# A change to a kernel

A Trainium2 kernel in raw Bass. Each change is traced through the code before it is run; then its result is given, and at the end why.

## The inputs

From the reference program:

~~~python
D_MODEL = 1024
BATCH = 1
SEQ = 512
DEPTH = 1
ATTN_HEADS = 8
ATTN_KV_HEADS = 2
ATTN_HEAD_DIM = 64
Q_PER_KV = ATTN_HEADS // ATTN_KV_HEADS
WINDOW = 128
ATTN_BLOCK = WINDOW
ATTN_WIDTH = ATTN_HEADS * ATTN_HEAD_DIM
KV_WIDTH = ATTN_KV_HEADS * ATTN_HEAD_DIM
HGRN_HEADS = 4
HGRN_KEY_DIM = 128
HGRN_VAL_DIM = 128
HGRN_WIDTH = HGRN_HEADS * HGRN_VAL_DIM
HGRN_KEY_WIDTH = HGRN_HEADS * HGRN_KEY_DIM
HGRN_CHUNK = 32
MIX_WIDTH = ATTN_WIDTH + HGRN_WIDTH
IN_SPLITS = [ATTN_WIDTH, KV_WIDTH, KV_WIDTH, HGRN_KEY_WIDTH, HGRN_KEY_WIDTH, HGRN_WIDTH, HGRN_WIDTH]
IN_WIDTH = sum(IN_SPLITS)
N_GROUPS = 4
EXPERTS_PER_GROUP = 8
N_EXPERTS = N_GROUPS * EXPERTS_PER_GROUP
TOP_K = 2
EXPERT_FF = D_MODEL // 4
NORM_EPS = 1e-6
NEG_INF = -1e30
CTX_LEN = 256
GRID_W = 64
SGU_WIDTH = 1024
SGU_GROUPS = 8
SGU_GROUP_DIM = SGU_WIDTH // SGU_GROUPS
CHUNK = 128
TINY_DIM = 64
ATTN_BLOCK_2 = 128
ROPE_BASE = 10000.0
NA_HEADS = 16
NA_HEAD_DIM = 32
NA_WIDTH = NA_HEADS * NA_HEAD_DIM
def setup_inputs(seed=0):
    out = dict(first_inputs(seed))
    for name, value in second_inputs(seed + 1).items():
        if name != "x":
            out[name + "_2"] = value
    return out
def setup_inputs(seed=0):
    import zlib
    import numpy as np
    out = dict(_drawn_inputs(seed))
    spreads = {}
    factors = {'ln1_pre': 2.955,
     'ln1_post': 3.207,
     'ln2_post': 13.303,
     'attn_out_norm': 3.31,
     'hgrn_lb': 8.0,
     'hgrn_out_norm': 3.701,
     'b_router_group': 8.0,
     'b_router_expert': 3.698,
     'b_in_2': 15.474,
     'sgu_ln_b_2': 82.647,
     'na_rpb_2': 29.793,
     'attn_sinks': 8.0,
     'ctx_2': 25.84,
     'b_ada_2': 3.023,
     'sgu_ln_g_2': 9.554,
     'sgu_b_s_2': 9.303,
     'c_ctx_2': 6.795,
     'tiny_w_o_2': 3.37,
     'b_router_2': 3.001}
    for name, (base, spread) in spreads.items():
        noise = np.random.default_rng([zlib.crc32(name.encode()), seed]).standard_normal(out[name].shape)
        drawn = base * np.exp(spread * noise) if base else spread * noise
        out[name] = __import__('jax').numpy.asarray(drawn.astype(out[name].dtype))
    for name, factor in factors.items():
        out[name] = (out[name] * factor).astype(out[name].dtype)
    return out
~~~

## The kernel

This version passes the check below. Parts that the changes do not touch are left out, as marked.

~~~python
import concourse.bass as bass
from concourse import mybir
from contextlib import ExitStack
F32 = mybir.dt.float32
F32R = mybir.dt.float32r
I32 = mybir.dt.int32
U32 = mybir.dt.uint32
ALU = mybir.AluOpType
ACT = mybir.ActivationFunctionType
AXX = mybir.AxisListType.X
EPS = 1e-6
NEG = -1e30
class Queue:
    def __init__(self, sem):
        self.sem, self.items, self.n = sem, [], 0
    def do(self, fn, *toks):
        self.n += 1
        self.items.append((fn, tuple(flat(toks)), self.sem, 1))
        return (self.sem, self.n)
    def load(self, fn, sem, *toks):
        self.items.append((fn, tuple(flat(toks)), sem, 16))
    def last(self):
        return (self.sem, self.n)
    def emit(self, eng, seen):
        for fn, toks, sem, inc in self.items:
# ... lines 26 to 29 left out
            fn().then_inc(sem, inc)
class Loop:
    def __init__(self, queues, count, limit, toks, mark, read, soft, lazy, ahead):
# ... lines 33 to 36 left out
        self.queues, self.count, self.limit, self.toks = queues, count, limit, tuple(flat(toks))
        self.index = None
        self.per = {}
        for q in queues:
            for _, _, sem, inc in q.items:
                self.per[id(sem)] = (sem, self.per.get(id(sem), (sem, 0))[1] + inc)
    def emit(self, eng, which, seen):
# ... lines 44 to 50 left out
        for _, toks, _, _ in items:
# ... lines 52 to 58 left out
        if items:
            with eng.If(n > 0):
                with eng.Fori(0, n) as i:
# ... lines 62 to 68 left out
                    for fn, toks, sem, inc in items:
# ... lines 70 to 75 left out
                        fn().then_inc(sem, inc)
# ... lines 77 to 90 left out
        self.ap, self.free = ap[:, :], None
# ... lines 92 to 94 left out
    def next(self):
        self.i += 1
        return self.banks[(self.i - 1) % len(self.banks)]
def build(nc, a, out):
    ctx = ExitStack()
    with ctx:
        def sem(name):
            return ctx.enter_context(nc.semaphore(name))
        phases = []
        def queues(tag):
            qs = [Queue(sem(f"s_{n}{tag}")) for n in ("pe", "act", "dve", "pool")] + [Queue(None)]
            return qs
        PE, AC, DV, PO, SP = queues("")
        phases.append([PE, AC, DV, PO, SP])
        pe, act, dve, pool, sp = nc.tensor, nc.scalar, nc.vector, nc.gpsimd, nc.sync
        def snap():
            return [q.last() for q in (PE, AC, DV, PO) if q.n]
# ... lines 112 to 114 left out
        psum = [Bank(ctx.enter_context(nc.psum_tensor(f"ps{i}", [128, 512], F32))) for i in range(8)]
# ... lines 116 to 122 left out
        def tensor_at(name, n, dt, word):
            return nc.alloc_sbuf_tensor_at(name, [128, n], dt, offset=A_AT + 4 * word)[:, :]
        def cut(ap, k):
            return ap.rearrange("p (a b) -> p a b", a=k)
        NS = 6
        ring = [mem(2048) for _ in range(NS)]
        ringsem = [sem(f"s_ring{i}") for i in range(NS + 6)]
        freed = [None] * (NS + 6)
        uses = [0] * (NS + 6)
        turn = list(range(NS))
        def stream(src, n=2048):
# ... lines 134 to 137 left out
            SP.load(lambda: sp.dma_start(dst, src), ringsem[i], freed[i])
# ... lines 139 to 144 left out
        def group(name, pairs):
            s = sem(name)
# ... lines 147 to 149 left out
        X = mem(4096)
        HT_AT = top[0]
        HT = mem(4096)
        ACC_AT = top[0]
        ACC = mem(4096)
        SCR_AT = top[0]
        SCR = mem(4096)
        GA = mem(1024)
# ... lines 158 to 160 left out
        ident = mem(128)
# ... lines 162 to 172 left out
        MOD1 = mem(48)
# ... lines 174 to 180 left out
        eidx = mem(65)
        iota128 = mem(128)
        W2 = mem(256)
        ones = mem(128)
        LOW = top[0]
        x3, ht3, acc3, scr3 = (cut(v, n) for v, n in ((X, 4), (HT, 8), (ACC, 4), (SCR, 4)))
        s_x = sem("s_xin")
# ... lines 188 to 194 left out
        def mm(pairs, outap, toks, start=True, stop=True, check=False):
# ... lines 196 to 201 left out
        def bc(ap, shape):
            return ap.broadcast_to(shape)
        allb = Turn(psum)
# ... lines 205 to 214 left out
        def mod_pair(layer, sec, half):
            src, MOD, bias, width = mod_of[layer]
# ... lines 217 to 250 left out
        def spread(layer, sec, G, toks):
            _, MOD, _, width = mod_of[layer]
            for c in range(8):
                col = MOD[:, (sec * 8 + c) * width:(sec * 8 + c) * width + 1]
                dd = DV.do(lambda c=c, col=col: dve.tensor_scalar(G[:, c * 128:(c + 1) * 128], ident, col, None, ALU.mult),
                           d_mod[layer, sec], toks)
            for half in range(2):
                b = allb.next()
                g = G[:, half * 512:(half + 1) * 512]
                d = mm([(ones, g)], b.ap, [dd, rowsem, b.free])
                b.free = last = DV.do(lambda g=g, b=b: dve.tensor_copy(g, b.ap), d)
            return last
        def row(name, k=128):
            return a[name].partition_broadcast(k)
        def rstd(ss, r, n, width, toks):
            d = DV.do(lambda: dve.tensor_scalar(r, ss, 1.0 / width, EPS, ALU.mult, ALU.add), *toks)
# ... lines 267 to 275 stand in the diff
            d = sumsq([xv[:, t, :] for t in range(nt)], xn[:, 0, :], ss, toks)
            d = rstd(ss, r, nt, 1024, [d])
            ds = [DV.do(lambda t=t: dve.tensor_scalar(xn[:, t, :], xv[:, t, :], r[:, t:t + 1], None, ALU.mult), d)
                  for t in range(nt)]
            for k in range(8):
                b = allb.next()
                for t in range(nt):
                    d = PE.do(lambda k=k, t=t, b=b: pe.transpose(b.ap[:, t * 128:(t + 1) * 128],
                                                               xn[:, t, k * 128:(k + 1) * 128], ident),
                              ds, b.free, g0)
                b.free = d = DV.do(lambda k=k, b=b: dve.tensor_scalar(
                    dst[:, k, :], b.ap[:, 0:nt * 128], G[:, k:k + 1], S[:, k:k + 1], ALU.mult, ALU.add), d, ttoks)
            return d
        def transposes(srcs, dst, n, toks, eng=AC):
            ds = []
            for k in range(n):
                b = allb.next()
                for t in range(4):
                    d = PE.do(lambda k=k, t=t, b=b: pe.transpose(b.ap[:, t * 128:(t + 1) * 128], srcs(t, k), ident),
                              toks, b.free)
                if eng is AC:
                    b.free = AC.do(lambda k=k, b=b: act.activation(dst[:, k, :], b.ap, ACT.Copy), d)
# ... lines 298 to 301 left out
        rowsem = group("s_rows", [
# ... lines 303 to 310 left out
        G1 = mem(8)
        d_g = scale_cols(MOD1, 1, ln1p, G1, 1, 0, d_m1)
        LOW = top[0] = (top[0] + 15) // 16 * 16
        d_ht = norm_T(x3, 4, acc3, G1, MOD1[:, 0:8], ht3, [t_x], [d_g])
# ... lines 315 to 317 left out
        s_z = sem("s_z")
# ... lines 319 to 336 left out
        KD = cut(HT[:, 0:2048], 4)
# ... lines 338 to 345 left out
        def tokm(w, lhs, t, c0, c1, o, b, toks, bias=None):
# ... lines 347 to 365 left out
        b.free = d_k = AC.do(lambda b=b: act.activation(KT, b.ap, ACT.Copy), d)
# ... lines 367 to 369 left out
        freed[slot] = d
        b.free = d_v = DV.do(lambda b=b: dve.tensor_copy(V, cut(b.ap, 4)), d)
# ... lines 372 to 416 left out
        for n in range(4):
            P = PP[n % 2]
# ... lines 419 to 421 left out
            ds = []
# ... lines 423 to 434 left out
            d = DV.do(lambda: dve.tensor_tensor(mx, mx, sinks, ALU.max), d, rowsem)
            d2 = DV.do(lambda: dve.tensor_tensor(es, sinks, mx, ALU.subtract), d)
            d = DV.do(lambda P=P, k0=k0, kw=kw: dve.tensor_tensor(
                P[:, :, k0:256], P[:, :, k0:256], bc(mx.unsqueeze(2), [128, 8, kw]), ALU.subtract), d)
            d2 = AC.do(lambda: act.activation(es, es, ACT.Exp), d2)
            d = AC.do(lambda P=P, k0=k0: act.activation(P[:, :, k0:256], P[:, :, k0:256], ACT.Exp), d)
            d3 = DV.do(lambda P=P, k0=k0: dve.tensor_reduce(ls, P[:, :, k0:256], AXX, ALU.add), d)
            d3 = DV.do(lambda: dve.tensor_tensor(ls, ls, es, ALU.add), d3, d2)
# ... lines 443 to 480 left out
        DC = small[:, 104:168].rearrange("p (h n) -> p h n", h=4)
# ... lines 482 to 489 left out
        for h in range(4):
            db.append(DV.do(lambda h=h: dve.tensor_tensor_scan(B3[:, h, :], scanm, LG[:, h, :], 0.0, ALU.mult, ALU.add),
                            dk, rowsem, attn_done))
            d = AC.do(lambda h=h: act.activation(E3[:, h, :], B3[:, h, :], ACT.Exp), db[h])
            d2 = AC.do(lambda h=h: act.activation(KD[:, h, :], B3[:, h, :], ACT.Exp, scale=-1.0), db[h])
            dq.append(DV.do(lambda h=h: dve.tensor_tensor(QH[:, h, :], QH[:, h, :], E3[:, h, :], ALU.mult), d, d_sig))
            d3 = DV.do(lambda h=h: dve.tensor_copy(DC[:, h, :], E3[:, h, 31:512:32]), d)
# ... lines 497 to 515 left out
        d_a = []
        for t in range(4):
# ... lines 518 to 521 left out
            b.free = DV.do(lambda t=t, b=b: dve.copy_predicated(cut(at3[:, t, :], 4), hm, cut(b.ap, 4)), d, dz, rowsem)
            d_a.append(b.free)
        ST = [cut(LG.rearrange("p a b -> p (a b)")[:, i * 512:(i + 1) * 512], 4) for i in range(3)]
# ... lines 525 to 531 left out
        for t in range(4):
# ... lines 533 to 536 left out
            for j in range(4):
# ... lines 538 to 546 left out
                if n:
                    S = ST[n % 2]
# ... lines 549 to 552 left out
                if n < 15:
                    S2 = ST[(n + 1) % 2]
# ... lines 555 to 565 left out
        for t in range(4):
            hv = cut(acc3[:, t, 512:1024], 4)
            junk = E3[:, t, :]
# ... lines 569 to 579 left out
        allb = Turn(psum)
# ... lines 581 to 584 left out
        s_lp = sem("s_lp")
        LP = LBR
        lpn = [0]
        def post_row(GA, name, d_ga, dst, toks):
            AC.load(lambda: act.dma_start(dst, row(name)), s_lp, toks)
# ... lines 590 to 592 left out
        mixT = transposes(lambda t, k: acc3[:, t, k * 128:(k + 1) * 128], ht3, 8, [hg_done])
        def proj_rows(src, nb, lhs, dsts, toks, fin):
            ds = []
            for i in range(nb):
                slot, w, t = stream(src[i])
                w = cut(w, 8)
                for tp in range(2):
                    b = allb.next()
                    for tt in range(2):
                        d = tokm(w, lhs, 2 * tp + tt, 0, 256, b.ap[:, tt * 256:(tt + 1) * 256], b, [t, toks])
                    b.free = fin(i, tp, b, d)
                    ds.append(b.free)
                freed[slot] = d
            return ds
        d = proj_rows(a["wout1"], 4, ht3, None, mixT, lambda i, tp, b, d: DV.do(
            lambda: dve.tensor_copy(scr3[:, 2 * tp:2 * tp + 2, i * 256:(i + 1) * 256], cut(b.ap, 2)), d, hg_done))
        def add_normed(src, GA, toks, g):
# ... lines 610 to 624 stand in the diff
                d = mm([(ht3[:, k, t * 128:(t + 1) * 128], cut(wr, 8)[:, k, :]) for k in range(8)],
# ... lines 626 to 631 stand in the diff
        gx = cut(take(32), 4)
        gi = cut(take(32).bitcast(U32), 4)
        gf = take(4)
        goh = cut(take(16), 4)
        gsum, gw = take(4), take(4)
        es8 = cut(take(32), 4)
        e8 = cut(take(32), 4)
        ei = cut(take(32).bitcast(U32), 4)
        ef = cut(take(8), 4)
        ez, eq = cut(take(32), 4), take(4)
        ew = cut(take(8), 4)
        es_ = take(4)
        we = cut(take(32), 4)
        w1o = cut(take(32), 4)
        we1 = cut(take(32), 4)
        b, d = router(wr1, 36, br1, lg, d_ht)
# ... lines 648 to 653 stand in the diff
            d2 = DV.do(lambda t=t: dve.max_index(gi[:, t, :], gx[:, t, :], g8[:, t, :]), d2)
        d3 = DV.do(lambda: dve.tensor_copy(gf, gi[:, :, 0]), d2)
        d3 = DV.do(lambda: dve.tensor_tensor(goh, bc(iotas[:, 0:4].unsqueeze(1), [128, 4, 4]),
                                             bc(gf.unsqueeze(2), [128, 4, 4]), ALU.is_equal), d3)
        d = DV.do(lambda: dve.tensor_tensor(g8[:, :, 0:4], lg[:, :, 0:4], bc(gx[:, :, 0:1], [128, 4, 4]), ALU.subtract), d2)
        d = AC.do(lambda: act.activation(g8[:, :, 0:4], g8[:, :, 0:4], ACT.Exp), d)
        d = DV.do(lambda: dve.tensor_reduce(gsum, g8[:, :, 0:4], AXX, ALU.add), d)
        d_gw = DV.do(lambda: dve.reciprocal(gw, gsum), d)
        d = d3
        for g in range(4):
            dst = es8 if g == 0 else w1o
            d = DV.do(lambda g=g, dst=dst: dve.tensor_tensor(dst, lg[:, :, 4 + 8 * g:12 + 8 * g],
                                                           bc(goh[:, :, g:g + 1], [128, 4, 8]), ALU.mult), d)
            if g:
                d = DV.do(lambda: dve.tensor_tensor(es8, es8, w1o, ALU.add), d)
        for t in range(4):
            d2 = DV.do(lambda t=t: dve.max(e8[:, t, :], es8[:, t, :]), d)
            d2 = DV.do(lambda t=t: dve.max_index(ei[:, t, :], e8[:, t, :], es8[:, t, :]), d2)
        d_ef = DV.do(lambda: dve.tensor_copy(ef, ei[:, :, 0:2]), d2)
        d = DV.do(lambda: dve.tensor_tensor(ez, e8, bc(e8[:, :, 0:1], [128, 4, 8]), ALU.subtract), d2)
# ... lines 674 to 676 left out
        d = DV.do(lambda: dve.tensor_tensor(ew, ez[:, :, 0:2], bc(eq.unsqueeze(2), [128, 4, 2]), ALU.mult), d)
# ... lines 678 to 691 left out
        w1v = cut(W1, 4)
        m1v = cut(M1, 4)
        for g in range(4):
            DV.do(lambda g=g: dve.tensor_tensor(m1v[:, :, 8 * g:8 * g + 8], we1, bc(goh[:, :, g:g + 1], [128, 4, 8]),
                                                ALU.mult), d)
            d_w = DV.do(lambda g=g: dve.tensor_tensor(w1v[:, :, 8 * g:8 * g + 8], we, bc(goh[:, :, g:g + 1], [128, 4, 8]),
                                                      ALU.mult), d)
        def moe(experts, toks, HID):
# ... lines 700 to 704 left out
            for e, (sg, su, sd, wcol, d_w) in enumerate(experts):
# ... lines 706 to 711 left out
                for j in range(2):
                    b1, b2 = bg.next(), bg.next()
                    d1 = feat(wg, j, ht3, 512, b1, [tg, toks])
                    d2 = feat(wu, j, ht3, 512, b2, [tu])
# ... lines 716 to 721 left out
                for t in range(4):
                    for half in range(2):
# ... lines 724 to 729 left out
                        elif wcol is None:
                            b.free = DV.do(lambda o=o, b=b: dve.tensor_tensor(o, b.ap, o, ALU.add), d, DV.last())
                        else:
                            b.free = DV.do(lambda o=o, b=b, w=wcol(t): dve.scalar_tensor_tensor(
                                o, b.ap, w, o, ALU.mult, ALU.add), d, d_w, DV.last())
                freed[sl_d] = d
                hfree[e % 2] = d
                first = False
            return snap()
        def hids(n):
            return [cut(mem(1024, n + 1024 * i), 2) for i in range(2)]
        at = LOW + 2600
        XB = [take(1024) for _ in range(2)]
        HB = [take(256) for _ in range(2)]
        TB = [take(256) for _ in range(2)]
        YB = [take(1024) for _ in range(2)]
        DSP = take(1800)
# ... lines 747 to 777 stand in the diff
                v = DSP[:, cursor[0]:cursor[0] + n]
                cursor[0] += n
                return v
            b = allb.next()
            for t in range(4):
                d = mm([(ones, Mk[:, u, :]) for u in range(t)] + [(ltri, Mk[:, t, :])], b.ap[:, t * E:(t + 1) * E],
                       [toks, rowsem, b.free])
            d = mm([(ones, Mk[:, t, :]) for t in range(4)], b.ap[:, 4 * E:5 * E], [])
            pos, cnt = cut(tk(4 * E), 4), tk(E)
            d1 = DV.do(lambda: dve.tensor_copy(pos, cut(b.ap[:, 0:4 * E], 4)), d, toks)
            b.free = d2 = DV.do(lambda: dve.tensor_copy(cnt, b.ap[:, 4 * E:5 * E]), d)
# ... lines 789 to 835 stand in the diff
        def number(P, I, bank, toks, free):
            d = mm([(P[:, t, :], TID[:, t, :]) for t in range(4)], bank.ap[:, 0:2], [toks, bank.free])
            bank.free = e = DV.do(lambda: dve.tensor_scalar(I, bank.ap[:, 0:1], 1024.0, None, ALU.add), d, free)
            return d, e
        def turn_rows(G, X, banks, toks, free):
            ds = []
            for i in range(2):
                b = banks.next()
                for c in range(4):
                    k = 4 * i + c
                    d = PE.do(lambda k=k, c=c, b=b: pe.transpose(b.ap[:, c * 128:(c + 1) * 128],
                                                                 G[:, k * 128:(k + 1) * 128], ident), toks, b.free)
                if i:
                    b.free = DV.do(lambda i=i, b=b: dve.tensor_copy(X[:, i * 512:(i + 1) * 512], b.ap), d, free)
                else:
                    b.free = AC.do(lambda i=i, b=b: act.activation(X[:, i * 512:(i + 1) * 512], b.ap, ACT.Copy), d, free)
                ds.append(b.free)
            return d, ds
        def gate_up(B, X, w, toks, H, bank, free):
            if B == 128:
                d = []
                for q in range(2):
                    d.append(mm([(X[:, k, :], w(k)) for k in range(4 * q, 4 * q + 4)], bank.ap, [toks[q], bank.free],
# ... lines 859 to 945 left out
        def experts(tag, E, B, D, H, gu, dn, Yd, toks):
            per = 128 // B
            U = E // per
            bx, bi, bg, bt, by = Turn(psum[0:2]), psum[2], Turn(psum[3:5]), psum[5], Turn(psum[6:8])
            for b in psum:
                b.free = snap()
            s_y = [sem(f"s_y{tag}{i}") for i in range(2)]
            s_x = [sem(f"s_x{tag}{i}") for i in range(NX)]
# ... lines 954 to 959 left out
            def stage_number(u):
                P, I, G = PB[u % 2], IDX[u % NX], XG[u % NX]
                pos = D["posm"][:, :, per * u:per * u + per]
                P4 = P.rearrange("p t (j s) -> p t j s", j=per)
                d = DV.do(lambda: dve.tensor_tensor(
                    P4, bc(iota128[:, 0:B].unsqueeze(1).unsqueeze(1), [128, 4, per, B]), bc(pos.unsqueeze(3), [128, 4, per, B]),
                    ALU.is_equal), D["d_posm"], rowsem, g[u - 2].pe_i if u >= 2 else toks)
# ... lines 967 to 974 left out
            def stage_gate(e):
# ... lines 976 to 978 left out
                X = cut(XB[e // per % 2], 8)[:, :, B * (e % per):B * (e % per) + B]
# ... lines 980 to 990 left out
            def stage_down(e):
# ... lines 992 to 999 left out
                f[e].y = ds
            def stage_out(e):
                i = e % 2
                for to, fr in static_out(YB[i], Yd[e]):
                    AC.load(lambda to=to, fr=fr: act.dma_start(to, fr), s_y[i], f[e].y)
                    ny[i] += 16
            dz = [PO.do(lambda G=G: pool.memset(G, 0.0), toks) for G in XG]
            for u in range(NX):
                stage_number(u)
            for i in range(NS, len(ring)):
                freed[i] = [freed[i], (s_x[0], 16)]
            stage_rows(0)
            for e in range(E + 2):
                if e < E:
                    stage_gate(e)
                if 0 <= e - 1 < E:
                    stage_turn(e - 1)
                if (e + 1) % per == 0:
                    u = (e + 1) // per
                    if u < U:
                        stage_rows(u)
                    if u + NX - 1 < U and u > 0:
                        stage_number(u + NX - 1)
                if 0 <= e - 1 < E:
# ... lines 1024 to 1029 stand in the diff
            s_w, s_yl, s_xl = [sem(f"s_w{tag}{i}") for i in range(3)], sem(f"s_yl{tag}"), sem(f"s_xl{tag}")
            P, X, H, T, Y = PB[0], XB[0], HB[0], TB[0], YB[0]
            w0, w1, w2 = ring[0], ring[1], ring[2]
            tab = D["tab"]
            held = {}
            def load(n, at):
                if n == 0:
                    held["e"] = sp.value_load(tab[0:1, at()], min_val=0, max_val=E - 1)
                e = held["e"]
                src = (gu[bass.ds(e, 1), 0], gu[bass.ds(e, 1), 1], dn[bass.ds(e, 1)])[n]
                src = src.rearrange("a p n -> (a p) n")
                return sp.dma_start((w0, w1, w2)[n], src)
            gs, S, S2 = D["gs"], D["s1"], D["s2"]
            def slots(toks):
                d = DV.do(lambda: dve.tensor_scalar(S, gs, 0.0, None, ALU.is_ge), toks)
                d2 = DV.do(lambda: dve.tensor_scalar(S2, gs, float(B), None, ALU.is_lt), toks)
                d = DV.do(lambda: dve.tensor_tensor(S, S, S2, ALU.mult), d, d2)
                d = DV.do(lambda: dve.scalar_tensor_tensor(S, gs, 1.0, S, ALU.add, ALU.mult), d)
                d = DV.do(lambda: dve.tensor_reduce(S2[:, :, 0], S, AXX, ALU.max), d)
                d = DV.do(lambda: dve.tensor_scalar(S2[:, :, 0], S2[:, :, 0], -1.0, None, ALU.add), d)
                d = DV.do(lambda: dve.tensor_tensor(P, bc(iota128.unsqueeze(1), [128, 4, 128]), bc(S2[:, :, 0:1], [128, 4, 128]),
                                                    ALU.is_equal), d)
                return DV.do(lambda: dve.tensor_scalar(gs, gs, -float(B), None, ALU.add), d)
# ... lines 1053 to 1060 left out
            PE, AC, DV, PO, SP = qs = queues(tag + "l")
            for b in psum:
                b.free = None
            d, d_x = turn_rows(XG[0], X, Turn(psum[0:2]), (s_xl, 16), None)
            d_p = slots(None)
            X = cut(X, 8)[:, :, 0:B]
            c0, c1 = cut(w0, 4), cut(w1, 4)
            d_g, d_h = gate_up(B, X, lambda k: (c0 if k < 4 else c1)[:, k % 4, :], [[(s_w[0], 16), d_x[0]], [(s_w[1], 16), d_x[1]]],
# ... lines 1069 to 1071 left out
            d_d, ds = down(B, T, cut(w2, 2), [(s_w[2], 16), d_t], Y, Turn(psum[6:8]), (s_yl, 0))
# ... lines 1073 to 1080 left out
            loop = [Loop(qs, D["nov"][0:1, 0:1], O, [toks, D["d_tab"]], sem(f"s_mark{tag}"), sem(f"s_read{tag}"), [s_xl], [s_yl] + s_w, s_w + [s_xl])]
            phases.append(loop[0])
            PE, AC, DV, PO, SP = queues(tag + "m")
            phases.append([PE, AC, DV, PO, SP])
            for b in psum:
                b.free = None
            turn[:] = range(NS)
            for i in range(NS):
                freed[i] = None
        def combine(tag, K, D, Yd, first, d_w):
            rows = Yd.rearrange("a s d -> (a s) d")
            s_c = [sem(f"s_c{tag}{i}") for i in range(4)]
            last = [None] * 4
            n = 0
            for t in range(4):
                for k in range(K):
                    i = n % 4
                    PO.load(lambda i=i, t=t, k=k: pool.indirect_dma_start(
                        CB_[i], None, rows, bass.IndirectOffsetOnAxis(ap=D["gi"][:, t, k:k + 1], axis=0)),
                        s_c[i], last[i], D["d_gi"])
                    tok = (s_c[i], 16 * (n // 4 + 1))
                    w = D["w8"][:, t, k:k + 1]
                    if first and k == 0:
                        last[i] = DV.do(lambda i=i, t=t, w=w: dve.tensor_scalar(acc3[:, t, :], CB_[i], w, None, ALU.mult), tok, d_w)
                    else:
# ... lines 1106 to 1117 stand in the diff
        d = combine("a", 2, D1, Y1, True, None)
        allb = Turn(psum)
        d_x = add_normed(acc3, GA, [d], d_ga2)
        for b in psum:
            b.free = snap()
        allb = Turn(psum)
        two = snap()
        at = LOW
        m2 = MOD2.rearrange("p (s j) -> p s j", j=2)
        G2, G2c, S2c, S2 = take(8), take(8), take(8), take(8)
        d_g = scale_cols(MOD2, 1, nmix, G2, 2, 0, d_m2)
        d_gc = scale_cols(MOD2, 1, nmix, G2c, 2, 1, d_m2)
        d_s0 = DV.do(lambda: dve.tensor_copy(S2, m2[:, 0:8, 0]), d_m2)
        d_s1 = DV.do(lambda: dve.tensor_copy(S2c, m2[:, 0:8, 1]), d_m2)
        UT = cut(take(4096), 8)
        HC_AT = at
        HC = cut(take(2048), 8)
        TT_AT = at
        TT = cut(take(768), 4)
        TTC = cut(take(128), 2)
        TQ, TK, TKC = take(512), take(512), take(256)
# ... lines 1139 to 1146 stand in the diff
        GB = cut(SCR[:, 0:2048], 2)
        WSQ = cut(SCR[:, 2048:3072], 8)
        TWO = SCR[:, 3072:4096]
        BSR = take(1024)
        s_l2 = sem("s_l2")
        late = [(BIN[0:1, 0:1216], a["bin_row"][:, 0:1216]), (BIN[0:1, 1216:1728], a["bin_row"][:, 1216:1728]),
                (GB[:, 0, :], row("sgu_g")), (GB[:, 1, :], row("sgu_b")), (WSQ, a["sgu_w"]), (TWO[0:64, :], a["tiny_w"]),
                (BSR[0:1, :], a["bs_row"])]
        after = snap()
        for dst, src in late:
            AC.load(lambda d=dst, r=src: act.dma_start(d, r), s_l2, after)
# ... lines 1158 to 1160 left out
        for i in range(4):
            slot, w, t = stream(win[i])
            w = cut(w, 8)
            for j in range(2):
                c = 2 * i + j
                b = allb.next()
                d = feat(w, j, ht3, 512, b, [t, d_ht])
                b.free = AC.do(lambda c=c, b=b: act.activation(UT[:, c, :], b.ap, ACT.Gelu, bias=binc[:, c:c + 1]), d, two)
                d_u.append(b.free)
            freed[slot] = d
        for i in range(4):
            slot, w, t = stream(win[4 + i])
            w = cut(w, 8)
            for tp in range(2):
                b = allb.next()
                for tt in range(2):
                    d = tokm(w, ht3, 2 * tp + tt, 0, 256, b.ap[:, tt * 256:(tt + 1) * 256], b, [t, t_l2, rowsem],
# ... lines 1178 to 1184 left out
        b2 = []
# ... lines 1186 to 1193 left out
        b.free = d_tkc = AC.do(lambda b=b: act.activation(TKC[0:64, :], b.ap[0:64, 0:256], ACT.Identity, bias=binc[0:64, 45:46]), d)
# ... lines 1195 to 1197 left out
        b.free = d_tvc = DV.do(lambda b=b: dve.tensor_copy(TTC, cut(b.ap[:, 0:128], 2)), d)
        freed[slot] = d
# ... lines 1200 to 1209 left out
        for q in range(2):
# ... lines 1211 to 1213 left out
            d = DV.do(lambda x=x1: dve.tensor_tensor(tmpr, x, cs, ALU.mult), d_tt, rowsem, d_r, two)
            d2 = DV.do(lambda x=x2: dve.tensor_tensor(tmps, x, sn, ALU.mult), d_tt)
            d = DV.do(lambda o=o1: dve.tensor_tensor(o, tmpr, tmps, ALU.subtract), d, d2)
            d3 = DV.do(lambda x=x2: dve.tensor_tensor(tmpr, x, cs, ALU.mult), d)
            d4 = DV.do(lambda x=x1: dve.tensor_tensor(tmps, x, sn, ALU.mult), d)
# ... lines 1219 to 1228 left out
        s1, mu, s2, r2 = (sv[:, 4 * i:4 * i + 4] for i in range(4))
# ... lines 1230 to 1232 left out
        ds = []
        for t in range(4):
            d1 = DV.do(lambda t=t: dve.tensor_scalar(VN[:, t, :], VN[:, t, :], mu[:, t:t + 1], None, ALU.subtract), d)
# ... lines 1236 to 1239 left out
        for t in range(4):
            d1 = DV.do(lambda t=t: dve.scalar_tensor_tensor(VN[:, t, :], VN[:, t, :], r2[:, t:t + 1], GB[:, 0, :],
# ... lines 1242 to 1245 left out
        for half in range(2):
# ... lines 1247 to 1253 left out
        def attn(items):
# ... lines 1255 to 1263 left out
            for i in range(N + 2):
                if i < N:
                    l, rl_, rc, scale, bias, _, _, _, toks, _ = items[i]
                    P = PBUF[i % 3]
                    st = stat[i % 3]
                    b1, b2 = sb.next(), sb.next()
                    d1 = mm([(l, rl_)], b1.ap, [toks, b1.free])
                    d2 = mm([(l, rc)], b2.ap[:, 0:256], [toks, b2.free])
# ... lines 1272 to 1284 left out
                if 1 <= i <= N:
                    k = i - 1
                    P = PBUF[k % 3]
                    T = PTB[k % 2]
                    b1, b2 = tb.next(), tb.next()
# ... lines 1290 to 1298 left out
                if i >= 2:
                    k = i - 2
                    _, _, _, _, _, v, wd, o, toks, done = items[k]
                    T = PTB[k % 2]
# ... lines 1303 to 1318 left out
        allb = Turn(psum)
# ... lines 1320 to 1323 left out
        b.free = d_to = DV.do(lambda b=b: dve.tensor_copy(TQ[0:64, :], b.ap[0:64, :]), dd)
        d_oa = []
        for g in range(8):
            b = allb.next()
            mm([(ones[0:1, :], bc(BSR[0:1, g * 128:(g + 1) * 128].unsqueeze(1), [1, 4, 128]))], cut(b.ap, 4),
               [t_l2, rowsem, b.free], stop=False, check=True)
# ... lines 1330 to 1337 left out
        NK = cut(ACC[:, 2048:4096], 4)
        NV = cut(SCR[:, 0:2048], 4)
        NKC = cut(SCR[:, 2048:3072], 4)
# ... lines 1341 to 1361 left out
        for i in range(2):
            slot, w, t = stream(win[13 + i])
            w = cut(w, 8)
            for tp in range(3):
                src = ht3 if tp < 2 else HC
# ... lines 1367 to 1374 left out
        s_nb = [sem(f"s_nb{i}") for i in range(4)]
# ... lines 1376 to 1378 left out
        OBT = NQ
# ... lines 1380 to 1393 left out
        def na_scores(i):
# ... lines 1395 to 1399 left out
            b1, b2 = sb.next(), sb.next()
            q = QZ[:, r, t * 128:(t + 1) * 128]
            d1 = mm([(q, NK[:, c, :])], b1.ap, [d_qz[h], d_n, b1.free])
            d2 = mm([(q, NKC[:, c, :])], b2.ap[:, 0:256], [b2.free])
# ... lines 1404 to 1417 left out
        def na_turn(i):
            P, T = PBUF[i % 3], PT8[i % 8]
            b1, b2 = tb.next(), tb.next()
# ... lines 1421 to 1457 left out
        allb = Turn(psum)
# ... lines 1459 to 1462 left out
        for i in range(4):
# ... lines 1464 to 1468 left out
            for j in range(2):
                c = 2 * i + j
                js = slice(j * 128, (j + 1) * 128)
                b3, b4, b1, b2 = (allb.next() for _ in range(4))
# ... lines 1473 to 1475 left out
                d4 = feat(wgb, j, ht3, 512, b4, [tgb])
                p4 = AC.do(lambda b4=b4, c=c: act.activation(SG[1], b4.ap, ACT.Sigmoid, bias=binc[:, 24 + c:25 + c]), d4, d_mt[-1:])
                b4.free = p4
                d1 = mm([(wa[:, k, js], UT[:, k, :]) for k in range(8)], b1.ap, [ta, d_oa, b1.free])
                d2 = mm([(wb[:, k, js], OBT[:, k, :]) for k in range(4)], b2.ap, [tb_, d_obt, b2.free])
                b1.free = d3 = DV.do(lambda b1=b1: dve.tensor_tensor(SG[0], SG[0], b1.ap, ALU.mult), d1, p3)
                b2.free = dd = DV.do(lambda b2=b2: dve.tensor_tensor(SG[1], SG[1], b2.ap, ALU.mult), d2, p4)
                d_mt.append(DV.do(lambda c=c: dve.tensor_tensor(MT[:, c, :], SG[0], SG[1], ALU.add), d3, dd, na_done))
            freed[s3_], freed[s4_], freed[s1_], freed[s2_] = d, d4, d1, d2
        GMX, GFF = (mem(1024, free_at + 1024 * n) for n in range(2))
        d_gm = spread(1, 2, GMX, na_done)
        d_gf = spread(1, 5, GFF, na_done)
        def addx(i, tp, b, d):
            o = acc3[:, 2 * tp:2 * tp + 2, i * 256:(i + 1) * 256]
            xx = x3[:, 2 * tp:2 * tp + 2, i * 256:(i + 1) * 256]
            g = bc(GMX[:, i * 256:(i + 1) * 256].unsqueeze(1), [128, 2, 256])
            d = DV.do(lambda: dve.tensor_tensor(o, cut(b.ap, 2), g, ALU.mult), d, d_gm, d_mt, snap() if i + tp == 0 else None)
            DV.do(lambda: dve.tensor_tensor(xx, xx, o, ALU.add), d)
            return d
        proj_rows(a["wout2"], 4, MT, None, d_mt, addx)
        d_x = DV.last()
        d_g = scale_cols(MOD2, 4, nffn, G2, 2, 0, d_m2)
        d_s0 = DV.do(lambda: dve.tensor_copy(S2, m2[:, 24:32, 0]), d_m2)
        d_ht = norm_T(x3, 4, scr3, G2, S2, ht3, [d_x, snap()], [d_g, d_s0])
        fence = snap()
        at = LOW + 64
        sc, bi, rp, mk, m2k = (cut(take(256), 4) for _ in range(5))
        t8 = cut(take(32), 4)
        ws = take(4)
# ... lines 1505 to 1510 stand in the diff
            d = DV.do(lambda t=t: dve.match_replace(rp[:, t, :], t8[:, t, :], bi[:, t, :], -3.0e38), d)
        d = DV.do(lambda: dve.tensor_tensor(mk, bi, rp, ALU.not_equal), d)
        d = DV.do(lambda: dve.tensor_copy(m2k, mk), d)
        d = DV.do(lambda: dve.tensor_tensor(mk, mk, sc, ALU.mult), d)
        d2 = DV.do(lambda: dve.tensor_reduce(ws, mk, AXX, ALU.add), d)
# ... lines 1516 to 1526 stand in the diff
        d = combine("b", 8, D2, Y2, False, None)
        FN = HC.rearrange("p a b -> p (a b)")[:, 0:1024]
        s_fn = sem("s_fn")
        AC.load(lambda: act.dma_start(FN, row("final_g")), s_fn, d)
        for t in range(4):
            d1 = DV.do(lambda t=t: dve.tensor_tensor(acc3[:, t, :], acc3[:, t, :], GFF, ALU.mult), d, d_gf)
            d1 = DV.do(lambda t=t: dve.tensor_tensor(x3[:, t, :], x3[:, t, :], acc3[:, t, :], ALU.add), d1)
        ss, r = small[:, 0:4], small[:, 4:8]
        dd = sumsq([x3[:, t, :] for t in range(4)], YB[0], ss, [d1, d])
        dd = rstd(ss, r, 4, 1024, [dd])
        s_out = sem("s_out")
        ov = out.rearrange("(t p) d -> p t d", p=128)
        for t in range(4):
            d1 = DV.do(lambda t=t: dve.scalar_tensor_tensor(x3[:, t, :], x3[:, t, :], r[:, t:t + 1], FN, ALU.mult, ALU.mult),
                       dd, (s_fn, 16))
            SP.load(lambda t=t: sp.dma_start(ov[:, t, :], x3[:, t, :]), s_out, d1)
# ... lines 1543 to 1566 left out
def _lay(i):
# ... lines 1568 to 1603 left out
    pos = np.stack([tt // 64, tt % 64], -1).astype(f)
# ... lines 1605 to 1658 left out
    nb = np.full((16, 2, 64, 16, 64), f(NEG), f)
# ... lines 1660 to 1677 left out
~~~

## The check

Each version is built for the chip and then run in the instruction-level simulator with its race detector on. The run must end, and the outputs must be finite and agree with the reference within bounds. A version can fail by a data race, a semaphore race, a deadlock, NaN or inf, wrong values, a read of memory that it has not written, or a refusal by the build. The simulator fills memory that was never written with NaN and refuses most reads of bytes that still belong to an earlier tile.

## Change 1, to the kernel above

~~~diff
--- before.py
+++ after.py
@@ -267,9 +267,10 @@
             d = AC.do(lambda: act.activation(r, r, ACT.Sqrt), d)
             return DV.do(lambda: dve.reciprocal(r, r), d)
         def sumsq(views, junk, ss, toks, junktok=None):
+            each = toks if len(toks) == len(views) else [toks] * len(views)
             for i, v in enumerate(views):
                 d = AC.do(lambda v=v, i=i: act.activation(junk, v, ACT.Square, accum_out=ss[:, i:i + 1]),
-                          toks, junktok, AC.last() if i else None)
+                          each[i], junktok, AC.last() if i else None)
             return d
         def norm_T(xv, nt, xn, G, S, dst, toks, ttoks):
             ss, r = small[:, 0:nt], small[:, 4:4 + nt]
@@ -610,15 +611,19 @@
             ss, r = small[:, 0:4], small[:, 4:8]
             dd = sumsq([src[:, t, :] for t in range(4)], HT[:, 0:1024], ss, toks, snap())
             dd = rstd(ss, r, 4, 1024, [dd])
+            ds = []
             for t in range(4):
                 d1 = DV.do(lambda t=t: dve.scalar_tensor_tensor(src[:, t, :], src[:, t, :], r[:, t:t + 1], GA,
                                                                 ALU.mult, ALU.mult), dd, g)
-                d1 = DV.do(lambda t=t: dve.tensor_tensor(x3[:, t, :], x3[:, t, :], src[:, t, :], ALU.add), d1)
-            return d1
+                ds.append(DV.do(lambda t=t: dve.tensor_tensor(x3[:, t, :], x3[:, t, :], src[:, t, :], ALU.add), d1))
+            return ds
         d_x1 = add_normed(scr3, GA, d, d_ga1)
         d_ga2 = post_row(GA, "ln2_post", spread(0, 5, GA, d_x1), LP, d_x1)
         d_g = scale_cols(MOD1, 4, ln2p, G1, 1, 0, d_m1)
-        d_ht = norm_T(x3, 4, scr3, G1, MOD1[:, 24:32], ht3, [d_x1], [d_g])
+        d_ht = norm_T(x3, 4, scr3, G1, MOD1[:, 24:32], ht3, d_x1, [d_g])
+        H1 = nc.dram_tensor("h_rows1", (512, 1024), F32, kind="Internal").ap()
+        H2 = nc.dram_tensor("h_rows2", (512, 1024), F32, kind="Internal").ap()
+        TID = tensor_at("tid", 8, F32R, LOW + 16272).rearrange("p (t j) -> p t j", t=4)
         def router(wr, n, br, dst, toks):
             b = allb.next()
             for t in range(4):
@@ -626,6 +631,23 @@
                        b.ap[:, t * n:(t + 1) * n], [toks, rowsem, b.free])
             b.free = None
             return b, d
+        def token_major(H, name, toks):
+            s = sem(name)
+            for t in range(4):
+                ds = []
+                for half in range(2):
+                    b = allb.next()
+                    for c in range(4):
+                        d = PE.do(lambda t=t, c=c, half=half, b=b: pe.transpose(
+                            b.ap[:, c * 128:(c + 1) * 128], ht3[:, 4 * half + c, t * 128:(t + 1) * 128], ident), toks, b.free)
+                    o = scr3[:, t, half * 512:(half + 1) * 512]
+                    b.free = AC.do(lambda b=b, o=o: act.activation(o, b.ap, ACT.Copy), d, toks)
+                    ds.append(b.free)
+                SP.load(lambda t=t: sp.dma_start(H[t * 128:(t + 1) * 128, :], scr3[:, t, :]), s, ds)
+            for t in range(4):
+                d = DV.do(lambda t=t: dve.tensor_scalar(TID[:, t, :], bc(eidx[:, 64:65], [128, 2]), 128.0 * t - 1024.0, None, ALU.add),
+                          toks, rowsem)
+            return [d, (s, 64)]
         at = LOW + 1024
         lg = cut(take(144), 4)
         g8 = cut(take(32), 4)
@@ -648,6 +670,7 @@
         b.free = d = DV.do(lambda b=b: dve.tensor_tensor(lg, cut(b.ap[:, 0:144], 4), bc(br1.unsqueeze(1), [128, 4, 36]), ALU.add),
                            d, snap())
         d2 = DV.do(lambda: dve.memset(g8, -3.0e38), snap())
+        d_hs = token_major(H1, "s_hr1", [d_ht])
         d = DV.do(lambda: dve.tensor_copy(g8[:, :, 0:4], lg[:, :, 0:4]), d, d2)
         for t in range(4):
             d2 = DV.do(lambda t=t: dve.max(gx[:, t, :], g8[:, t, :]), d)
@@ -747,31 +770,10 @@
         XG = [mem(1024, LOW + 13200 + 1024 * i) for i in range(3)] + [mem(1024, SCR_AT + 2048 + 1024 * i) for i in range(2)]
         NX = len(XG)
         IDX = [mem(1, LOW + 16288 + i).bitcast(I32) for i in range(NX)]
-        TID = tensor_at("tid", 8, F32R, LOW + 16272).rearrange("p (t j) -> p t j", t=4)
         PB = tensor_at("pb", 1024, F32R, LOW + 16304)
         PB = [cut(PB[:, 512 * i:512 * i + 512], 4) for i in range(2)]
         CB_ = [mem(1024, SCR_AT + 1024 * i) for i in range(4)]
-        def token_major(H, name, toks):
-            s = sem(name)
-            for t in range(4):
-                ds = []
-                for half in range(2):
-                    b = allb.next()
-                    for c in range(4):
-                        d = PE.do(lambda t=t, c=c, half=half, b=b: pe.transpose(
-                            b.ap[:, c * 128:(c + 1) * 128], ht3[:, 4 * half + c, t * 128:(t + 1) * 128], ident), toks, b.free)
-                    o = scr3[:, t, half * 512:(half + 1) * 512]
-                    if half:
-                        b.free = AC.do(lambda b=b, o=o: act.activation(o, b.ap, ACT.Copy), d, toks)
-                    else:
-                        b.free = DV.do(lambda b=b, o=o: dve.tensor_copy(o, b.ap), d, toks)
-                    ds.append(b.free)
-                SP.load(lambda t=t: sp.dma_start(H[t * 128:(t + 1) * 128, :], scr3[:, t, :]), s, ds)
-            for t in range(4):
-                d = DV.do(lambda t=t: dve.tensor_scalar(TID[:, t, :], bc(eidx[:, 64:65], [128, 2]), 128.0 * t - 1024.0, None, ALU.add),
-                          toks, rowsem)
-            return [d, (s, 64)]
-        def dispatch(E, B, Mk, Wd, toks):
+        def dispatch(E, B, Mk, Wd, K, toks):
             o = {}
             cursor = [0]
             def tk(n):
@@ -789,47 +791,48 @@
             pm = cut(tk(4 * E), 4)
             d3 = DV.do(lambda: dve.scalar_tensor_tensor(pm, pos, 1.0, Mk, ALU.add, ALU.mult), d1)
             o["posm"], o["d_posm"] = pm, DV.do(lambda: dve.tensor_scalar(pm, pm, -1.0, None, ALU.add), d3)
-            nb, ce, aa, junk = tk(E), tk(E), tk(E), tk(E)
-            d = DV.do(lambda: dve.tensor_scalar(nb, cnt, float(B), None, ALU.is_gt), d2)
-            for m in range(2, 512 // B):
-                d = DV.do(lambda m=m: dve.scalar_tensor_tensor(nb, cnt, float(m * B), nb, ALU.is_gt, ALU.add), d)
             if B == 128:
                 big = tk(E).bitcast(I32)
                 o["big"], o["d_big"] = big, DV.do(lambda: dve.tensor_scalar(big, cnt, 64.0, None, ALU.is_gt), d2)
-            d_ce = d = DV.do(lambda: dve.tensor_tensor_scan(ce, ones[:, 0:E], nb, 0.0, ALU.mult, ALU.add), d)
-            d = DV.do(lambda: dve.tensor_tensor(aa, ce, nb, ALU.subtract), d)
-            d = DV.do(lambda: dve.tensor_tensor(aa, aa, eidx[:, 0:E], ALU.subtract), d)
-            d_a = DV.do(lambda: dve.tensor_scalar(aa, aa, float(E - 1), None, ALU.add), d)
-            G = cut(tk(4 * E), 4)
-            d = DV.do(lambda: dve.tensor_scalar(G, pos, float(B), None, ALU.is_ge), d1)
-            d = DV.do(lambda: dve.tensor_tensor(G, G, bc(aa.unsqueeze(1), [128, 4, E]), ALU.mult), d, d_a)
-            d = DV.do(lambda: dve.tensor_tensor(G, G, bc(eidx[:, 0:E].unsqueeze(1), [128, 4, E]), ALU.add), d)
-            d = DV.do(lambda: dve.scalar_tensor_tensor(G, G, float(B), pos, ALU.mult, ALU.add), d)
-            d = DV.do(lambda: dve.scalar_tensor_tensor(G, G, 1.0, Mk, ALU.add, ALU.mult), d)
-            d = DV.do(lambda: dve.tensor_scalar(G, G, -1.0, None, ALU.add), d)
-            g8, w8 = cut(tk(32), 4), cut(tk(32), 4)
-            gi = cut(tk(32).bitcast(I32), 4)
-            gs = cut(tk(32), 4)
-            o["s1"], o["s2"] = cut(tk(32), 4), cut(tk(32), 4)
-            for t in range(4):
-                d1 = DV.do(lambda t=t: dve.max(g8[:, t, :], G[:, t, :]), d)
-            d2 = DV.do(lambda: dve.tensor_copy(gi, g8), d1)
-            o["gs"], o["d_gs"] = gs, DV.do(lambda: dve.tensor_scalar(gs, g8, -float(E * B), None, ALU.add), d1)
-            oe, tab, nov = tk(1), tk(128).bitcast(I32), tk(1).bitcast(I32)
-            d = DV.do(lambda: dve.tensor_scalar(junk, ce, eidx[:, 64:65], None, ALU.is_le, ALU.add, accum_out=oe), d_ce)
-            b2 = allb.next()
-            d = PE.do(lambda: pe.transpose(b2.ap[0:1, 0:128], oe, ident), d, b2.free)
-            b2.free = d3 = DV.do(lambda: dve.tensor_scalar(tab[0:1, :], b2.ap[0:1, 0:128], float(E - 1), None, ALU.min), d)
-            d4 = DV.do(lambda: dve.tensor_copy(nov[0:1, :], ce[0:1, E - 1:E]), d_ce)
-            o["tab"], o["nov"], o["d_tab"] = tab, nov, [d3, d4]
-            def weights(K):
+            def rest(bank):
+                d1, d2 = d_pos, d_cnt
+                nb, ce, aa, junk = tk(E), tk(E), tk(E), tk(E)
+                d = DV.do(lambda: dve.tensor_scalar(nb, cnt, float(B), None, ALU.is_gt), d2)
+                for m in range(2, 512 // B):
+                    d = DV.do(lambda m=m: dve.scalar_tensor_tensor(nb, cnt, float(m * B), nb, ALU.is_gt, ALU.add), d)
+                d_ce = d = DV.do(lambda: dve.tensor_tensor_scan(ce, ones[:, 0:E], nb, 0.0, ALU.mult, ALU.add), d)
+                d = DV.do(lambda: dve.tensor_tensor(aa, ce, nb, ALU.subtract), d)
+                d = DV.do(lambda: dve.tensor_tensor(aa, aa, eidx[:, 0:E], ALU.subtract), d)
+                d_a = DV.do(lambda: dve.tensor_scalar(aa, aa, float(E - 1), None, ALU.add), d)
+                G = cut(tk(4 * E), 4)
+                d = DV.do(lambda: dve.tensor_scalar(G, pos, float(B), None, ALU.is_ge), d1)
+                d = DV.do(lambda: dve.tensor_tensor(G, G, bc(aa.unsqueeze(1), [128, 4, E]), ALU.mult), d, d_a)
+                d = DV.do(lambda: dve.tensor_tensor(G, G, bc(eidx[:, 0:E].unsqueeze(1), [128, 4, E]), ALU.add), d)
+                d = DV.do(lambda: dve.scalar_tensor_tensor(G, G, float(B), pos, ALU.mult, ALU.add), d)
+                d = DV.do(lambda: dve.scalar_tensor_tensor(G, G, 1.0, Mk, ALU.add, ALU.mult), d)
+                d = DV.do(lambda: dve.tensor_scalar(G, G, -1.0, None, ALU.add), d)
+                g8, w8 = cut(tk(32), 4), cut(tk(32), 4)
+                gi = cut(tk(32).bitcast(I32), 4)
+                gs = cut(tk(32), 4)
+                o["s1"], o["s2"] = cut(tk(32), 4), cut(tk(32), 4)
+                for t in range(4):
+                    d1 = DV.do(lambda t=t: dve.max(g8[:, t, :], G[:, t, :]), d)
+                d2 = DV.do(lambda: dve.tensor_copy(gi, g8), d1)
+                o["gs"], o["d_gs"] = gs, DV.do(lambda: dve.tensor_scalar(gs, g8, -float(E * B), None, ALU.add), d1)
+                oe, tab, nov = tk(1), tk(128).bitcast(I32), tk(1).bitcast(I32)
+                d = DV.do(lambda: dve.tensor_scalar(junk, ce, eidx[:, 64:65], None, ALU.is_le, ALU.add, accum_out=oe), d_ce)
+                b2 = bank
+                d = PE.do(lambda: pe.transpose(b2.ap[0:1, 0:128], oe, ident), d, b2.free)
+                b2.free = d3 = DV.do(lambda: dve.tensor_scalar(tab[0:1, :], b2.ap[0:1, 0:128], float(E - 1), None, ALU.min), d)
+                d4 = DV.do(lambda: dve.tensor_copy(nov[0:1, :], ce[0:1, E - 1:E]), d_ce)
+                o["tab"], o["nov"], o["d_tab"] = tab, nov, [d3, d4]
                 for t in range(4):
                     for k in range(K):
-                        d = DV.do(lambda t=t, k=k: dve.scalar_tensor_tensor(
+                        DV.do(lambda t=t, k=k: dve.scalar_tensor_tensor(
                             junk, G[:, t, :], g8[:, t, k:k + 1], Wd[:, t, :], ALU.is_equal, ALU.mult,
                             accum_out=w8[:, t, k:k + 1]), d1, DV.last())
-                return d
-            o["weights"], o["gi"], o["w8"], o["d_gi"] = weights, gi, w8, d2
+                o["gi"], o["w8"], o["d_gi"] = gi, w8, d2
+            o["rest"], d_pos, d_cnt = rest, d1, d2
             return o
         class Front:
             pass
@@ -1024,6 +1027,8 @@
                     stage_down(e - 1)
                 if 0 <= e - 2 < E:
                     stage_out(e - 2)
+                if e == 0:
+                    D["rest"](bi)
             return [(s_y[i], ny[i]) for i in range(2)]
         def further(tag, E, B, K, O, D, Hd, gu, dn, Yd, toks):
             nonlocal PE, AC, DV, PO, SP
@@ -1106,12 +1111,10 @@
                         last[i] = DV.do(lambda i=i, t=t, w=w: dve.scalar_tensor_tensor(
                             acc3[:, t, :], CB_[i], w, acc3[:, t, :], ALU.mult, ALU.add), tok, d_w, DV.last())
                     n += 1
+            for i in range(NS):
+                freed[i] = [(s_c[j], 16 * (n // 4)) for j in range(4)]
             return DV.last()
-        H1 = nc.dram_tensor("h_rows1", (512, 1024), F32, kind="Internal").ap()
-        H2 = nc.dram_tensor("h_rows2", (512, 1024), F32, kind="Internal").ap()
-        d_hs = token_major(H1, "s_hr1", [d_ht, snap()])
-        D1 = dispatch(32, 64, m1v, w1v, [d_w, snap()])
-        d_w8 = D1["weights"](2)
+        D1 = dispatch(32, 64, m1v, w1v, 2, [d_w, snap()])
         widen([HT_AT, HT_AT + 2048, SCR_AT, ACC_AT, ACC_AT + 2048], [d_hs, snap()])
         d_y = experts("a", 32, 64, D1, H1, a["egu1"], a["ed1"], Y1, [d_hs, t_z, snap()])
         further("a", 32, 64, 2, 15, D1, H1, a["egu1"], a["ed1"], Y1, [d_y, snap()])
@@ -1139,8 +1142,8 @@
         s_cx = sem("s_cx")
         CXT = cut(ACC[:, 0:2048], 2)
         AC.load(lambda: act.dma_start(CXT, a["ctx"].rearrange("(t p) d -> p t d", p=128)), s_cx, two)
-        d_ht = norm_T(x3, 4, scr3, G2, S2, ht3, [d_x], [d_g, d_s0])
-        d_hc = norm_T(CXT, 2, scr3, G2c, S2c, HC, [(s_cx, 16), snap()], [d_gc, d_s1, two])
+        d_ht = norm_T(x3, 4, scr3, G2, S2, ht3, d_x, [d_g, d_s0])
+        d_hc = norm_T(CXT, 2, scr3, G2c, S2c, HC, [[(s_cx, 16), snap()]], [d_gc, d_s1, two])
         VN = acc3
         BIN_AT = at
         BIN = take(1728)
@@ -1505,6 +1508,7 @@
         w2v = cut(W2, 4)
         b, d = router(wr2, 64, br2, None, d_ht)
         b.free = d = AC.do(lambda b=b: act.activation(sc, cut(b.ap[:, 0:256], 4), ACT.Sigmoid), d, fence)
+        d_hs = token_major(H2, "s_hr2", [d_ht, fence])
         d_b = DV.do(lambda: dve.tensor_tensor(bi, sc, bc(br2.unsqueeze(1), [128, 4, 64]), ALU.add), d, fence)
         for t in range(4):
             d = DV.do(lambda t=t: dve.max(t8[:, t, :], bi[:, t, :]), d_b, fence)
@@ -1516,11 +1520,9 @@
         d2 = DV.do(lambda: dve.reciprocal(ws, ws), d2)
         d2 = DV.do(lambda: dve.tensor_scalar(ws, ws, 2.5, None, ALU.mult), d2)
         d_w = DV.do(lambda: dve.tensor_tensor(w2v, mk, bc(ws.unsqueeze(2), [128, 4, 64]), ALU.mult), d2)
-        d_hs = token_major(H2, "s_hr2", [d_ht, fence, snap()])
         d_sh = moe([(a["sg2"][0], a["su2"][0], a["sd2"][0], None, None)], [d_ht], hids(LOW + 64 + 2500))
         allb = Turn(psum)
-        D2 = dispatch(64, 128, m2k, w2v, [d_w, d_sh])
-        d_w8 = D2["weights"](8)
+        D2 = dispatch(64, 128, m2k, w2v, 8, [d_w, d_sh])
         widen([HT_AT, HT_AT + 2048, SCR_AT], [d_hs, d_sh, snap()])
         d_y = experts("b", 64, 128, D2, H2, a["egu2"], a["ed2"], Y2, [d_hs, d_sh, snap()])
         further("b", 64, 128, 8, 31, D2, H2, a["egu2"], a["ed2"], Y2, [d_y, snap()])
~~~

### Trace

1. The diff, in order.
- `sumsq`: a per-view token list `each`, used when `len(toks) == len(views)`.
- `add_normed`: returns four DVE tokens instead of one. `norm_T` of layer 1 takes `d_x1` directly.
- `H1`, `H2`, `TID` and `token_major` move up. All of its copies now go to ACT.
- Layer 1 calls `token_major` after the router copy, with `[d_ht]`. It touches `scr3`, `ht3`, `TID`, `allb` banks and `s_hr1`.
- `dispatch` takes `K`. Its tail becomes `rest(bank)`, called once in `experts` at `e == 0` with `bi` = `psum[2]`.
- `combine` sets `freed[0..5]` to the final `s_c` values.
- The layer 2 norms take `d_x` and a double list. Layer 2 calls `token_major` earlier, with `[d_ht, fence]`.

2. Which visible calls select per-view tokens? The first `norm_T` passes `[t_x]`, length 1 against 4. `add_normed(scr3, GA, d, ...)` passes the list from `proj_rows`, 4*2 = 8 tokens against 4 views, so all are applied to each. `add_normed(acc3, GA, [d], ...)` has length 1. The context norm passes `[[(s_cx, 16), snap()]]`, length 1 against 2 views, so neither view loses a token. The second layer's `[d_x, snap()]` and the final `[d1, d]` have length 2 against 4. Of these visible calls, only the two norms over `x3` given `d_x1` and `d_x` directly split. Any callers in the left-out lines cannot be checked.

3. Splitting in layer 1. For i=0, ACT reads `x3[:,0]` and writes `xn[:,0,:]` = `scr3[:,0]`, waiting only for `d_x1[0]`. That token is the add that reads `src[:,0]` and writes `x3[:,0]`. The DVE adds for t=1..3 touch `scr3[:,1..3]`, and no junk lands there. For i=3, `x3[:,3]` is read after `d_x1[3]`. `ss[:,0]` is rewritten after the earlier `rstd` read it, because `d_x1[0]` follows `dd`. `r` is rewritten by DVE only after all four sums, hence after t=3 used `r[:,3]`. The full-width `xn[:,t]` writes follow `rstd`. No unordered pair.

4. Splitting in layer 2. `SCR` held `CB_` before. Could the junk write at `scr3[:,0]` meet a gather or its reader? `add_normed(acc3, ..., [d], ...)` waits for `DV.last()` of `combine`, and those DVE operations waited for each gather's semaphore. `d_x[0]` follows through `rstd`. The following context norm carries `snap()`, which includes the PE reads of `scr3`. Closed.

5. `token_major` in layer 1 without `snap()`. Its ACT copies write `scr3`. The last readers are the `norm_T` transposes, and `d_ht` is the DVE evacuation of k=7, which waited for the last of them. MATMULs complete in program order on the Trainium skill's TensorE page, "TensorE: Matmul & The Clock Gate", so the earlier ones are done too. `ht3` is only read. DMA t stores `scr3[:,t]` after both halves' tokens. Four DMAs raise `s_hr1` to 64 and the only wait is for 64, the full total.

6. Banks. For t=0, half 0 and half 1 take two banks; over t=3 eight are used, so the router's bank comes round. Its `b.free` was None inside `router`, but is set to the DVE copy before `token_major` runs. In layer 2 it is set to the ACT sigmoid. PE waits for it. ACT may read PSUM in fp32 and write SBUF, so the new copy is legal. The local `d` in `token_major` does not disturb the outer `d`, which the next `tensor_copy(g8...)` still needs.

7. `TID` at LOW+16272..16279. `LOW` was rounded before the first `norm_T`, and no printed line alters it before the old position. The router scratch starts at LOW+1024; its printed takes come to roughly 520 words, far below. `XG[2]` ends at LOW+16272, `IDX` starts at LOW+16288 and `PB` at 16304. Nothing printed overwrites `TID` between its new write and `number`. DVE writes it before `number` reads it, with `d_hs` in the experts' `toks`.

8. Layer 2 `token_major`. `fence` is a snapshot after `norm_T`. The router, sigmoid and routing operate on scratch from LOW+64, and `moe` uses hidden buffers at LOW+2564..4612 and `acc3`. None of these is `scr3`. It already preceded `moe` on the queues, and `widen` still receives `d_hs` and a fresh snapshot before `SCR` and `HT` become ring slots.

9. `rest`: names. At its call `d_pos` and `d_cnt` have been bound to the `pos` and `cnt` copies; `d1` and `d2` are not reassigned between those copies and that line. `rest` assigns its own `d1`, `d2`. `o` is filled for `gs`, `s1`, `s2`, `tab`, `nov`, `gi`, `w8`. `further` and `combine` read them after `experts` has been built. The printed parts of `experts` use only `posm` and `d_posm`; `big` is still set eagerly. Further uses inside the left-out stages are unseen.

10. `rest`: storage still alive? `DSP` starts at LOW+2600+2048+512+512+2048 = LOW+7720 and ends at LOW+9520. The printed cursor total for E=64 is 640+256+256+192+130 = 1474, within 1800, and the move adds nothing. The rings cover HT, SCR and ACC; `XG` lies above LOW+13200 or in SCR. `m2k` is the fifth take from LOW+64, LOW+1088..1343, below `XB`; `W2` is below LOW. `W1` and `M1` are allocated in left-out lines; if taken after the router scratch they end near LOW+1800, also below LOW+2600. Late reads of `Mk` and `Wd` find their data in the visible layout.

11. `rest`: bank `psum[2]`. Before `e == 0`, `stage_number(0..4)` each write `bi` and leave `bank.free = e`, the DVE read. The transpose waits for `b2.free`, the fifth of these, and for `oe`. DVE then reads row 0 and sets `b2.free = d3`, for which the next `number` waits. For a middle unit such as u=5 the mm follows `d3`. No collision and no stale bank.

12. Could the new order deadlock? PE stops at the transpose until `oe`. The DVE chain to `oe` needs only `d_pos`, `d_cnt` and DVE items queued before it, which depend on PE items before the transpose. DVE then waits for the transpose only. Nothing waits for a later item. The E+2 loop calls `rest` once.

13. `w8` has no token in `combine` (`d_w` is None). It is written in `experts`, and `further` receives `snap()` containing the last DVE value, with a loop between. The last product is therefore complete before the new phase begins.

14. `combine`'s `freed`. For K=2, n=8: each `s_c[j]` gets two DMAs, final 32 = 16*(8//4). For K=8, n=32: eight each, 128. Later streams wait for exactly the final value. The gathers depend on `d_gi` and DVE, not on SP streams, so SP cannot close a cycle.

15. Forecast: no printed place fails. The riskiest new access is the transpose of `rest` into `psum[2]` between the numbering matmuls; `b2.free = d3` together with the wait on `b2.free` closes it. Residual risk sits in unseen `sumsq` callers and in the placement of `W1`/`M1`. A pass is expected.

Verdict before the run: it passes the check (chance of passing: 87 in 100).

### Result

The version passed the check.

## Why change 1 passed

A near version failed with a data race:

~~~text
RaceCondition: Single-core race (core 0)
WRITE(arena_49) without proper synchronization with prior op WRITE(arena_49) which is Activation instruction #272, but this WRITE is only synchronized with Activation instructions through #271.
Prior Instruction I-11566 : ACT Activation wait:S[s_cx]>=16 out=[dt.float32@arena_49_set+24576:[[53000, 128], [1, 1024]], dt.float32@arena_49_set+33562:[[53000, 128], [1, 1]]] in=[dt.float32@arena_49_set+20480:[[53000, 128], [1, 1024]], 0, 1, 0] func=ActivationFunctionType.Square  update:S[s_actam]++1
[cut]
~~~

From that version to this one:

~~~diff
--- before.py
+++ after.py
@@ -668,8 +668,8 @@
         we1 = cut(take(32), 4)
         b, d = router(wr1, 36, br1, lg, d_ht)
-        d_hs = token_major(H1, "s_hr1", [d_ht])
         b.free = d = DV.do(lambda b=b: dve.tensor_tensor(lg, cut(b.ap[:, 0:144], 4), bc(br1.unsqueeze(1), [128, 4, 36]), ALU.add),
                            d, snap())
         d2 = DV.do(lambda: dve.memset(g8, -3.0e38), snap())
+        d_hs = token_major(H1, "s_hr1", [d_ht])
         d = DV.do(lambda: dve.tensor_copy(g8[:, :, 0:4], lg[:, :, 0:4]), d, d2)
         for t in range(4):
@@ -1144,5 +1144,5 @@
         AC.load(lambda: act.dma_start(CXT, a["ctx"].rearrange("(t p) d -> p t d", p=128)), s_cx, two)
         d_ht = norm_T(x3, 4, scr3, G2, S2, ht3, d_x, [d_g, d_s0])
-        d_hc = norm_T(CXT, 2, scr3, G2c, S2c, HC, [(s_cx, 16), snap()], [d_gc, d_s1, two])
+        d_hc = norm_T(CXT, 2, scr3, G2c, S2c, HC, [[(s_cx, 16), snap()]], [d_gc, d_s1, two])
         VN = acc3
         BIN_AT = at
@@ -1508,6 +1508,6 @@
         w2v = cut(W2, 4)
         b, d = router(wr2, 64, br2, None, d_ht)
+        b.free = d = AC.do(lambda b=b: act.activation(sc, cut(b.ap[:, 0:256], 4), ACT.Sigmoid), d, fence)
         d_hs = token_major(H2, "s_hr2", [d_ht, fence])
-        b.free = d = AC.do(lambda b=b: act.activation(sc, cut(b.ap[:, 0:256], 4), ACT.Sigmoid), d, fence)
         d_b = DV.do(lambda: dve.tensor_tensor(bi, sc, bc(br2.unsqueeze(1), [128, 4, 64]), ALU.add), d, fence)
         for t in range(4):
~~~

The easiest break is the new rule in `sumsq`: `each = toks if len(toks) == len(views) else [toks] * len(views)`. It guesses from a length, and the context norm has two views. Passed as `[(s_cx, 16), snap()]`, its list has length 2. View 0 then waits only for the load, and `snap()` goes to view 1. The passing version writes `[[(s_cx, 16), snap()]]`, length 1, so both Squares wait for both.

The near run shows what this prevents. The printed Square waits on `S[s_cx]>=16`. It reads at +20480 and writes 1024 words at +24576, which is 4096 words on: by the layout `ACC` then `SCR`, `CXT[:, 0, :]` and `xn[:, 0, :]` in `scr3`.

The message cuts off the other write. Likely it is the preceding layer-2 norm's DVE write of `xn[:, 0, :]`, which waits through `rstd` for the ACT Sqrt. That would be Activation #271, with the context Square #272 next on the queue. Nothing then keeps #272 behind the DVE write and the transposes that read `scr3`. With `snap()` on view 0 it waits for them.

The deciding rule comes from the code's length test and the message: a write needs a wait that covers the other engine's access. Two of the norms over `x3`, those given the four add tokens `d_x1` and `d_x`, do split, safely: each view needs only its own add.

On a chip. No chip run of this version is shown, and a pass in the simulator leaves that open.

The trace in hindsight. The forecast was right. Step 2 decided it, with "length 1 against 2 views, so neither view loses a token", and step 4 tied that `snap()` to the reads of `scr3`.

Step 11 is false for the second layer: "waits for `b2.free`, the fifth of these" and "u=5 the mm follows `d3`". There B is 128 and `per` is 1, so at e=0 u=1 and `stage_number(5)` is queued before `D["rest"](bi)`. The transpose waits for the sixth, and the first mm after `d3` is u=6. The bank stays safe.

Step 10's `W1`/`M1` placement is a guess, and steps 9 and 11 lean on left-out stage lines. The pass settles these, and step 2's doubt about unseen `sumsq` callers, for the simulated run only.

To carry over. When a helper starts to choose between one shared wait list and one entry per view by comparing lengths, count the length of every caller's list against its views, and check what each view's access still waits for where the two agree.
